# A change to a kernel

A Trainium2 kernel in Tile for eight cores. Each change is traced through the code before it is run; then its result is given, and at the end why.

## The inputs

From the reference program:

~~~python
D_MODEL = 4096
BATCH = 1
SEQ = 256
DEPTH = 1
CHUNK = 64
LEFT_CHUNKS = 8
BAND = LEFT_CHUNKS + 1
ATT_WIDTH = D_MODEL // 2
CONV_WIDTH = D_MODEL - ATT_WIDTH
N_HEADS = 16
HEAD_DIM = ATT_WIDTH // N_HEADS
MAX_REL = 256
CONV_K = 31
PLE_DIM = 256
EPS = 1e-6
NEG_INF = -1e30
IN_COLS = 4 * ATT_WIDTH + 3 * CONV_WIDTH
kernel_name = "hymba_chunked_attn_conformer_conv_block"
_drawn_inputs = setup_float32
def setup_float32(seed: int = 0) -> dict:
    key = jax.random.key(0)
    ks = jax.random.split(key, 20)
    n = jax.random.normal
    f = jnp.float32
    return {
        "x": n(ks[0], (BATCH, SEQ, D_MODEL), f),
        "p": n(ks[1], (DEPTH, BATCH, SEQ, PLE_DIM), f),
        "norm_in_g": 1.0 + 0.05 * n(ks[2], (DEPTH, D_MODEL), f),
        "w_in": n(ks[3], (DEPTH, D_MODEL, IN_COLS), f) * D_MODEL ** -0.5,
        "rel_table": 0.1 * n(ks[4], (DEPTH, N_HEADS, 2 * MAX_REL + 1), f),
        "w_dw": n(ks[5], (DEPTH, CONV_K, CONV_WIDTH), f) * CONV_K ** -0.5,
        "b_dw": 0.02 * n(ks[6], (DEPTH, CONV_WIDTH), f),
        "conv_ln_g": 1.0 + 0.05 * n(ks[7], (DEPTH, CONV_WIDTH), f),
        "conv_ln_b": 0.02 * n(ks[8], (DEPTH, CONV_WIDTH), f),
        "w_pw": n(ks[9], (DEPTH, CONV_WIDTH, CONV_WIDTH), f) * CONV_WIDTH ** -0.5,
        "b_pw": 0.02 * n(ks[10], (DEPTH, CONV_WIDTH), f),
        "attn_out_g": 1.0 + 0.05 * n(ks[11], (DEPTH, ATT_WIDTH), f),
        "conv_out_g": 1.0 + 0.05 * n(ks[12], (DEPTH, CONV_WIDTH), f),
        "w_out": n(ks[13], (DEPTH, D_MODEL, D_MODEL), f) * D_MODEL ** -0.5,
        "ple_norm_g": 1.0 + 0.05 * n(ks[14], (DEPTH, D_MODEL), f),
        "w_ple_gate": n(ks[15], (DEPTH, D_MODEL, D_MODEL), f) * D_MODEL ** -0.5,
        "b_ple_gate": 0.02 * n(ks[16], (DEPTH, D_MODEL), f),
        "w_ple": n(ks[17], (DEPTH, PLE_DIM, D_MODEL), f) * PLE_DIM ** -0.5,
        "final_g": 1.0 + 0.05 * n(ks[18], (D_MODEL,), f),
    }
def setup_float32(seed=0):
    import zlib
    import numpy as np
    out = dict(_drawn_inputs(seed))
    spreads = {}
    factors = {'b_dw': 3.814,
     'conv_ln_g': 2.827,
     'conv_ln_b': 8.0,
     'b_pw': 5.087,
     'attn_out_g': 3.434,
     'conv_out_g': 3.451,
     'ple_norm_g': 27.21,
     'b_ple_gate': 64.0}
    for name, (base, spread) in spreads.items():
        noise = np.random.default_rng([zlib.crc32(name.encode()), seed]).standard_normal(out[name].shape)
        drawn = base * np.exp(spread * noise) if base else spread * noise
        out[name] = __import__('jax').numpy.asarray(drawn.astype(out[name].dtype))
    for name, factor in factors.items():
        out[name] = (out[name] * factor).astype(out[name].dtype)
    return out
def setup_inputs():
    return {k: jnp.asarray(v).astype(jnp.bfloat16) for k, v in setup_float32(0).items()}
~~~

## The kernel

This version passes the check below.

~~~python
import concourse.bass as bass
import concourse.tile as tile
from concourse import mybir
from concourse.kernels.custom_comms.operand import DstId, remote_transfer
from concourse.libnrt import PhysicalAddress, get_dma_mask_from_physical, logical_to_physical_core_id
from concourse.masks import make_identity
BF = mybir.dt.bfloat16
F32 = mybir.dt.float32
AF = mybir.ActivationFunctionType
ALU = mybir.AluOpType
AX = mybir.AxisListType
ENG = mybir.EngineType
CORES = ("core_a", "core_b", "hbm")
EPS = 1e-6
NEG = -1e30
def input_shard_spec():
    return {
        "rel_table": (None, CORES, None),
        "w_dw": (None, None, CORES),
        "b_dw": (None, CORES),
        "conv_ln_g": (None, CORES),
        "conv_ln_b": (None, CORES),
        "w_pw": (None, None, CORES),
        "b_pw": (None, CORES),
        "attn_out_g": (None, CORES),
        "conv_out_g": (None, CORES),
        "w_out": (None, None, CORES),
        "ple_norm_g": (None, CORES),
        "w_ple_gate": (None, None, CORES),
        "b_ple_gate": (None, CORES),
        "w_ple": (None, None, CORES),
        "final_g": (CORES,),
    }
def kernel(tc: tile.TileContext, ins: dict, outs: list) -> None:
    nc = tc.nc
    out = outs[0]
    with (
        tc.sbuf_pool(name="const", bufs=1) as cp,
        tc.sbuf_pool(name="wgt", bufs=1) as wp,
        tc.sbuf_pool(name="work", bufs=1) as sb,
        tc.psum_pool(name="ps", bufs=1) as pp,
    ):
        _body(tc, nc, ins, out, cp, wp, sb, pp)
def _body(tc, nc, ins, out, cp, wp, sb, pp):
    x = ins["x"][0]
    w_in = ins["w_in"][0]
    def ct(shape, dt, name):
        return cp.tile(shape, dt, name=name, tag=name)
    def wt(shape, dt, name, tag=None, bufs=1):
        return sb.tile(shape, dt, name=name, tag=tag or name, bufs=bufs)
    def acc(name):
        return pp.tile([128, 512], F32, name=name, tag="acc", bufs=5)
    def trp(shape, dt, name):
        return pp.tile(shape, dt, name=name, tag="tr", bufs=3)
    def wchunk(shape, name):
        return wp.tile(shape, BF, name=name, tag="w", bufs=19)
    st_all = ct([128, 8, 4], F32, "st_all")
    s_full = ct([128, 8, 514], BF, "s_all")
    s_all = s_full[:, :, 0:512]
    ya_full = ct([128, 8, 522], BF, "ya_all")
    ya_all = ya_full[:, :, 0:516]
    yc_full = ct([128, 8, 522], BF, "yc_all")
    yc_all = yc_full[:, :, 0:516]
    xo = ct([128, 12 * 256 + 4], BF, "xo")
    xr = ct([128, 12 * 256 + 4], BF, "xr")
    h1_all = ct([128, 8, 514], BF, "h1_all")
    h_all = [s_full, h1_all]
    o_all = [ya_full[:], yc_full[:]]
    with (
        tc.manual_schedule(engines={ENG.PE, ENG.SP, ENG.DVE, ENG.Activation, ENG.Pool}),
        tc.collective(
            replica_groups=[list(range(8))],
            shared_outs=[t[:] for t in (xr, st_all, s_full, ya_full, yc_full, h1_all)],
            sems=12,
        ) as cc,
    ):
        def exchange(i, dst, src):
            inc = cc.remote_dma_broadcast_einops(
                dst[:].bitcast(mybir.dt.uint16) if dst.dtype == BF else dst[:], src[:].bitcast(mybir.dt.uint16) if src.dtype == BF else src[:], remote_sem=cc.sems[i], repeat="R p f -> S p R f"
            )
            cc.wait_inc(cc.sems[i], inc, acquire=[dst[:]])
        vec0 = ct([20, 128], BF, "vec0")
        warm = ct([128, 512], BF, "warm")
        nc.vector.memset(warm[:], 0.0)
        wps = acc("warm_ps")
        def warm_up(n):
            for _ in range(n):
                nc.tensor.matmul(wps[:], lhsT=warm[:, 0:128], rhs=warm[:], start=True, stop=True)
        warm_up(5)
        ident = ct([128, 128], BF, "ident")
        make_identity(nc, ident[:])
        xs, wa = [], []
        def load_x(ci):
            xc = wt([128, 2, 512], BF, f"xs{ci}", "xs", 5)
            cols = slice(ci * 512, ci * 512 + 512) if ci < 2 else bass.ds(own0 + (ci - 2) * 512, 512)
            (nc.scalar if ci < 2 else nc.sync).dma_start(out=xc[:], in_=x[:, cols].rearrange("(t p) k -> p t k", p=128))
            if ci == 0:
                nc.scalar.dma_start(out=vec0[0:8, :], in_=ins["norm_in_g"][0, 0:1024].rearrange("(a b) -> a b", b=128))
            xs.append(xc)
        def rows_of(ci):
            return ci * 512 if ci < 2 else own0 + (ci - 2) * 512 if ci < 5 else oth0 + (ci - 5) * 512
        def w_rows(ci, n, col):
            r = rows_of(ci)
            return w_in[slice(r, r + n) if ci < 2 else bass.ds(r, n), bass.ds(pid * 256 + col, 256)].rearrange("(c p) n -> p c n", p=128)
        def gate_dma(dma, behind):
            if behind is not None:
                tc.add_manual_dep(dma.ins, behind.ins.name, mybir.DependencyInfo(mybir.DependencyClass.Sync, mybir.DependencyReason.DATA),
                                  reason="the exchange goes first")
        def load_wa(ci, behind=None):
            wc = wchunk([128, 4, 512], f"wa{ci}")
            for g in range(2):
                if ci == 0:
                    for c in (2 * g, 2 * g + 1):
                        rows = w_in[c * 128:(c + 1) * 128, bass.ds(pid * 256 + 8192, 256)]
                        rows = bass.AP(rows.tensor, rows.offset, [rows.ap[0], [2048, 2], [1, 256]])
                        nc.sync.dma_start(out=wc[:, c, :].rearrange("p (g n) -> p g n", n=256), in_=rows)
                    continue
                if ci != 5:
                    gate_dma(nc.sync.dma_start(out=wc[:, :, g * 256:(g + 1) * 256], in_=w_rows(ci, 512, 8192 + 2048 * g)), None if g else behind)
            wa.append(wc)
            if ci == 5:
                load_wa5(0)
        def load_wa5(half, behind=None):
            for g in range(2):
                rows = w_in[bass.ds(rows_of(5) + half * 256, 256), bass.ds(pid * 256 + 8192 + 2048 * g, 256)]
                gate_dma(nc.sync.dma_start(out=wa[5][:, 2 * half:2 * half + 2, g * 256:(g + 1) * 256], in_=rows.rearrange("(c p) n -> p c n", p=128)),
                         None if g else behind)
        load_x(0)
        load_x(1)
        tanh0 = ct([128, 1], F32, "tanh0")
        nc.scalar.activation(tanh0[:], warm[:, 0:1], AF.Tanh)
        pid = nc.sync.partition_id()
        half = pid % 2
        own0 = half * 1536 + 1024
        oth0 = half * (-1536) + 2560
        for ci in range(5):
            if ci > 1:
                load_x(ci)
            if ci != 2:
                load_wa(ci if ci < 2 else ci - 1)
            if ci == 1:
                nc.sync.dma_start(out=vec0[8:20, :], in_=ins["norm_in_g"][0, bass.ds(own0, 1536)].rearrange("(a b) -> a b", b=128))
        load_wa(4)
        load_wa(5)
        omsg = [ct([128, 522], BF, f"omsg{t}") for t in range(2)]
        for m in omsg:
            nc.gpsimd.memset(m[:, 516:520].bitcast(F32), 0.0)
            nc.gpsimd.memset(m[:, 520:522].bitcast(F32), 4096 * EPS / 8)
        antid = ct([128, 128], BF, "antid")
        nc.gpsimd.memset(antid[:], 0.0)
        nc.gpsimd.affine_select(out=antid[:], in_=antid[:], compare_op=ALU.not_equal, fill=1.0,
                                base=-127, pattern=[[1, 128]], channel_multiplier=1)
        for t in (ya_full, yc_full):
            nc.gpsimd.memset(t[:, :, 516:522], 0.0)
        onesb = ct([128, 1], BF, "onesb")
        nc.vector.memset(onesb[:], 1.0)
        mhalf = ct([128, 2], F32, "mhalf")
        nc.vector.memset(mhalf[:], -0.5)
        vec1 = ct([78, 128], BF, "vec1")
        nc.gpsimd.dma_start(out=vec1[0:62, :], in_=ins["w_dw"][0].rearrange("k (j p) -> (k j) p", p=128))
        row = 62
        vrow = {}
        for nm in ("b_dw", "conv_ln_g", "conv_ln_b", "b_pw", "attn_out_g", "conv_out_g", "ple_norm_g"):
            n = ins[nm].shape[1] // 128
            nc.gpsimd.dma_start(out=vec1[row:row + n, :], in_=ins[nm][0].rearrange("(a b) -> a b", b=128))
            vrow[nm] = row
            row += n
        def load_in(name, base, behind=None, cs=range(4), tiles=None):
            tiles = [] if tiles is None else tiles
            for c in cs:
                t = wchunk([128, 8, 256], f"{name}{c}")
                for lo, ci in ((0, 4), (4, 5)) if c == 2 else ((0, 2 * c),):
                    n = 4 if c == 2 else 8
                    gate_dma(nc.sync.dma_start(out=t[:, lo:lo + n, :], in_=w_rows(ci, n * 128, base)), behind if c == cs[0] and lo == 0 else None)
                tiles.append(t)
            return lambda kt: tiles[kt // 8][:, kt % 8, :]
        def load_512(name, w, cs, behind=None):
            for c in cs:
                t = wchunk([128, 4, 512], f"{name}{c}")
                gate_dma(nc.sync.dma_start(out=t[:], in_=w[c * 512:(c + 1) * 512, :].rearrange("(c p) n -> p c n", p=128)), behind if c == cs[0] else None)
                big[name].append(t)
        def load_gate(side, cs, behind=None):
            for c in cs:
                if side == 0:
                    big["wg"].append(wchunk([128, 4, 512], f"wg{c}"))
                cols = slice(side * 256, side * 256 + 256)
                gate_dma(nc.sync.dma_start(out=big["wg"][c][:, :, cols], in_=ins["w_ple_gate"][0, c * 512:(c + 1) * 512, cols].rearrange("(c p) n -> p c n", p=128)),
                         behind if c == cs[0] else None)
        big = {"wo": [], "wg": []}
        wo = lambda kt: big["wo"][kt // 4][:, kt % 4, :]
        wg = lambda kt: big["wg"][kt // 4][:, kt % 4, :]
        xT = [ct([128, 256], BF, f"xT{k}") for k in range(8)]
        for part in (xo, xr):
            xT += [part[:, k * 256:(k + 1) * 256] for k in range(12)]
        ssq = ct([128, 2, 2], F32, "ssq")
        ssq_own = ct([128, 2, 3], F32, "ssq_own")
        gin = ct([128, 20], F32, "gin")
        def load_gin(lo, n):
            gin_ps = trp([128, 20], BF, f"gin_ps{lo}")
            nc.tensor.transpose(gin_ps[:, 0:lo + n], vec0[0:lo + n, :], ident[0:lo + n, 0:lo + n])
            nc.vector.tensor_copy(gin[:, lo:lo + n], gin_ps[:, lo:lo + n])
        def chip_of(arm):
            me = arm.logical % 8
            return me, [logical_to_physical_core_id(arm.logical - me + r, arm.node_id_4 & 1, trn_type="TRN2") for r in range(8)]
        def send_pair():
            u16 = mybir.dt.uint16
            for arm in tc.SwitchCoreId([ENG.Pool], n=256):
                me, chip = chip_of(arm)
                to = PhysicalAddress.from_phys(chip[me ^ 1])
                mask = get_dma_mask_from_physical(chip[me], chip[me ^ 1])
                assert mask == 0xffff
                cc.remote_dma_fused([remote_transfer(
                    dst_ids=[DstId(rid=to.rid, pnc=to.pnc)], dma_engine_mask=mask,
                    remote_sem=cc.sems[9].sem, src=xo[:].bitcast(u16), dst=xr[:].bitcast(u16))])
            cc.wait_inc(cc.sems[9], 16, acquire=[xr[:]])
        def xpose(kt):
            ci, q = kt // 4, kt % 4
            if kt in (0, 8):
                load_gin(kt, 12 if kt else 8)
            tp = trp([128, 256], BF, f"xtp{kt}") if kt < 3 or kt > 7 and kt % 4 < 3 else pp.tile([128, 256], BF, name=f"xtp{kt}", tag="acc", bufs=5)
            for t in range(2):
                nc.tensor.transpose(tp[:, t * 128:(t + 1) * 128], xs[ci][:, t, q * 128:(q + 1) * 128], ident[:])
            to = xT[kt][:] if kt < 8 else xT[kt]
            if kt in (1, 3, 5, 7, 9, 11, 13, 15):
                nc.scalar.activation(to, tp[:], AF.Copy, scale=gin[:, kt:kt + 1])
            else:
                nc.vector.tensor_scalar(out=to, in0=tp[:], scalar1=gin[:, kt:kt + 1], scalar2=None, op0=ALU.mult)
        def squares(ci):
            dst, at = (ssq, ci) if ci < 2 else (ssq_own, ci - 2)
            for t in range(2):
                jk = wt([128, 512], BF, f"sqj{ci}_{t}", "sqv" if ci in (1, 3) else "sqj", 1 if ci in (1, 3) else 2)
                if ci in (1, 3):
                    nc.vector.tensor_tensor_reduce(out=jk[:], in0=xs[ci][:, t, :], in1=xs[ci][:, t, :], scale=1.0, scalar=0.0,
                                                   op0=ALU.mult, op1=ALU.add, accum_out=dst[:, t, at:at + 1])
                else:
                    nc.scalar.activation(jk[:], xs[ci][:, t, :], AF.Square, accum_out=dst[:, t, at:at + 1])
        def rsqrt_cols(name, ssum, n, width=2):
            ms = wt([128, width], F32, name + "_ms")
            nc.vector.tensor_scalar(out=ms[:], in0=ssum, scalar1=1.0 / n, scalar2=EPS, op0=ALU.mult, op1=ALU.add)
            r = wt([128, width], F32, name)
            nc.gpsimd.tensor_tensor(out=r[:], in0=ms[:], in1=mhalf[:, 0:width], op=ALU.pow)
            return r
        def bcast_prep(name, r, w):
            r2 = wt([128, 2, w], BF, name + "_2")
            nc.vector.tensor_copy(r2[:, 0, :], r[:])
            nc.vector.tensor_tensor(out=r2[:, 1, :], in0=r[:], in1=r2[:, 0, :], op=ALU.subtract)
            wide = wt([128, 2 * w, 128], BF, name + "_w")
            nc.vector.tensor_copy(wide[:], r2[:].rearrange("p a b -> p (a b)").unsqueeze(2).broadcast_to([128, 2 * w, 128]))
            return wide
        def bcast_rows(ps, wide, w):
            for i in range(w):
                for part in range(2):
                    nc.tensor.matmul(ps[:, i * 128:(i + 1) * 128], lhsT=wide[:, part * w + i, :], rhs=ident[:],
                                     start=(part == 0), stop=(part == 1))
        hank = [ct([128, 256], BF, f"hank{h}") for h in range(2)]
        p_sb = ct([128, 2, 256], BF, "p_sb")
        b_bc = ct([128, 512], BF, "b_bc")
        gf_bc = ct([128, 512], BF, "gf_bc")
        def load_small():
            for h in range(2):
                base = ins["rel_table"][0, h:h + 1, 129:385]
                ap = bass.AP(base.tensor, base.offset, [[1, 128], [1, 256]])
                nc.sync.dma_start(out=hank[h][:], in_=ap)
            nc.sync.dma_start(out=p_sb[:], in_=ins["p"][0, 0].rearrange("(t p) k -> p t k", p=128))
            nc.sync.dma_start(out=b_bc[:], in_=ins["b_ple_gate"][0:1, :].broadcast_to([128, 512]))
            nc.sync.dma_start(out=gf_bc[:], in_=ins["final_g"][:].unsqueeze(0).broadcast_to([128, 512]))
        w = {}
        XT = lambda k: xT[k][:] if k < 8 else xT[k]
        def break_loads():
            w["q"] = load_in("wq", 0)
            w["k"] = load_in("wk", 2048)
            w["v"] = load_in("wv", 4096)
            w["za"] = load_in("wza", 6144)
            load_small()
            w["zc0"] = wchunk([128, 8, 256], "wzc0")
            nc.sync.dma_start(out=w["zc0"][:, 0:4, :], in_=w_rows(0, 512, 12288))
        ag = []
        def ag_mm(k, half=None):
            for i in range(4) if half is None else (2 * half, 2 * half + 1):
                nc.tensor.matmul(ag[i][:, 0:256], lhsT=wa[k // 4][:, k % 4, i * 128:(i + 1) * 128], rhs=XT(k),
                                 start=(k == 0), stop=(k == 31))
        def ag_chunk(ci):
            for half in range(2):
                for kt in range(4 * ci, 4 * ci + 4):
                    ag_mm(kt, half)
        for kt in range(8):
            xpose(kt)
        ag += [acc(f"ag{i}") for i in range(4)]
        squares(0)
        squares(1)
        for kt in range(4):
            ag_mm(kt)
        for kt in range(4, 8):
            ag_mm(kt, 0)
        for kt in range(4, 7):
            ag_mm(kt, 1)
        for kt in range(8, 16):
            xpose(kt)
            if kt == 11:
                ag_mm(7, 1)
        squares(2)
        squares(3)
        for kt in range(8, 12):
            ag_mm(kt, 0)
        ag_mm(8, 1)
        ag_mm(9, 1)
        for kt in range(16, 20):
            xpose(kt)
            if kt == 18:
                ag_mm(10, 1)
        ag_mm(11, 1)
        squares(4)
        last = nc.vector.tensor_reduce(out=xo[:, 3072:3076].bitcast(F32), in_=ssq_own[:], axis=AX.X, op=ALU.add)
        send_pair()
        load_wa5(1, last)
        for ci in range(6, 8):
            load_wa(ci)
        break_loads()
        ag_chunk(3)
        ag_chunk(4)
        for kt in range(20, 32):
            if kt == 24:
                sx = wt([128, 2], F32, "sx")
                nc.vector.tensor_reduce(out=sx[:], in_=ssq[:], axis=AX.X, op=ALU.add)
                for part in (xo, xr):
                    nc.vector.tensor_tensor(out=sx[:], in0=sx[:], in1=part[:, 3072:3076].bitcast(F32), op=ALU.add)
                rx = rsqrt_cols("rx", sx[:], 4096)
                rows_x = bcast_prep("rbx", rx, 2)
            ag_mm(kt)
        wq, wk, wv, wza = w["q"], w["k"], w["v"], w["za"]
        vec_ps = trp([128, 78], BF, "vec_ps")
        nc.tensor.transpose(vec_ps[:], vec1[:], ident[0:78, 0:78])
        vec = ct([128, 78], F32, "vec")
        nc.vector.tensor_copy(vec[:], vec_ps[:])
        hv = ct([128, 4], F32, "hv")
        r0 = vrow["conv_ln_g"]
        nc.vector.tensor_scalar(out=hv[:], in0=vec[:, r0:r0 + 4], scalar1=0.5, scalar2=None, op0=ALU.mult)
        def vcol(nm, j):
            return vec[:, vrow[nm] + j:vrow[nm] + j + 1]
        def proj_T(name, w, j, ps=None, kts=range(32)):
            ps = ps or acc(name)
            for kt in kts:
                nc.tensor.matmul(ps[:, 0:256], lhsT=w(kt)[:, j * 128:(j + 1) * 128], rhs=XT(kt), start=(kt == 0), stop=(kt == 31))
            return ps
        qT, kT, v = [], [], []
        q0 = proj_T("q0", wq, 0, kts=range(6))
        rb_ps = trp([128, 256], F32, "rb_ps")
        bcast_rows(rb_ps, rows_x, 2)
        rb = ct([128, 256], F32, "rb")
        nc.vector.tensor_copy(rb[:], rb_ps[:])
        upad = ct([128, 2, 286], F32, "upad")
        nc.gpsimd.memset(upad[:, :, 0:30], 0.0)
        for j in (1, 0):
            gh = wt([128, 256], F32, f"gh{j}", "f1", 5)
            nc.vector.scalar_tensor_tensor(out=gh[:], in0=ag[2 + j][:, 0:256], scalar=0.5, in1=rb[:], op0=ALU.mult, op1=ALU.mult)
            th = wt([128, 256], F32, f"gth{j}", "th", 2)
            nc.scalar.activation(th[:], gh[:], AF.Tanh)
            ah = wt([128, 256], F32, f"ah{j}", "f1", 5)
            nc.vector.scalar_tensor_tensor(out=ah[:], in0=ag[j][:, 0:256], scalar=0.5, in1=rb[:], op0=ALU.mult, op1=ALU.mult)
            nc.vector.scalar_tensor_tensor(out=upad[:, j, 30:286], in0=th[:], scalar=1.0, in1=ah[:], op0=ALU.add, op1=ALU.mult)
        cacc = ct([128, 2, 256], F32, "cacc")
        cpool = ct([128, 256], F32, "cpool")
        ub = ct([128, 2, 256], BF, "ub")
        usq = ct([128, 2, 256], BF, "usq")
        cextra = ct([128, 256], F32, "cextra")
        cpool2 = ct([128, 256], F32, "cpool2")
        chains = [(0, cacc[:, 0, :], list(range(16))), (1, cacc[:, 1, :], list(range(11))), (0, cextra[:], list(range(16, 31)))]
        taps = []
        for i in range(16):
            for j, dst, ks in chains:
                if i < len(ks):
                    taps.append((j, dst, ks[i], i == 0))
        def run_taps(n):
            for j, dst, k, first in [taps.pop(0) for _ in range(min(n, len(taps)))]:
                src = upad[:, j, k:k + 256]
                w = vec[:, 2 * k + j:2 * k + j + 1]
                if k == 0:
                    nc.vector.tensor_scalar(out=dst, in0=src, scalar1=w, scalar2=vcol("b_dw", j), op0=ALU.mult, op1=ALU.add)
                elif first:
                    nc.vector.tensor_scalar(out=dst, in0=src, scalar1=w, scalar2=None, op0=ALU.mult)
                else:
                    nc.vector.scalar_tensor_tensor(out=dst, in0=src, scalar=w, in1=dst, op0=ALU.mult, op1=ALU.add)
        for k in range(11, 31):
            dst = cpool2 if k % 2 else cpool
            pr = dst if k < 13 else wt([128, 256], F32, f"pr{k}", "pr", 3)
            nc.scalar.activation(pr[:], upad[:, 1, k:k + 256], AF.Copy, scale=vec[:, 2 * k + 1:2 * k + 2])
            if k >= 13:
                nc.gpsimd.tensor_tensor(out=dst[:], in0=dst[:], in1=pr[:], op=ALU.add)
        nc.gpsimd.tensor_tensor(out=cpool[:], in0=cpool[:], in1=cpool2[:], op=ALU.add)
        run_taps(5)
        proj_T("q0", wq, 0, q0, range(6, 20))
        q1 = proj_T("q1", wq, 1, None, range(16))
        for j, (ps, kts) in enumerate(((q0, range(20, 32)), (q1, range(16, 32)))):
            proj_T(f"q{j}", wq, j, ps, kts)
            t = ct([128, 256], BF, f"qT{j}")
            nc.vector.scalar_tensor_tensor(out=t[:], in0=ps[:, 0:256], scalar=128 ** -0.5, in1=rb[:], op0=ALU.mult, op1=ALU.mult)
            qT.append(t)
            run_taps(11)
        for j in range(2):
            ps = proj_T(f"k{j}", wk, j)
            t = ct([128, 256], BF, f"kT{j}")
            nc.vector.tensor_tensor(out=t[:], in0=ps[:, 0:256], in1=rb[:], op=ALU.mult)
            kT.append(t)
            run_taps(11)
        run_taps(100)
        nc.gpsimd.tensor_tensor(out=cacc[:, 1, :], in0=cacc[:, 1, :], in1=cpool[:], op=ALU.add)
        nc.scalar.copy(ub[:, 1, :], cacc[:, 1, :])
        nc.scalar.activation(usq[:, 1, :], cacc[:, 1, :], AF.Square)
        nc.vector.tensor_tensor(out=cacc[:, 0, :], in0=cacc[:, 0, :], in1=cextra[:], op=ALU.add)
        nc.vector.tensor_copy(ub[:, 0, :], cacc[:, 0, :])
        nc.scalar.activation(usq[:, 0, :], cacc[:, 0, :], AF.Square)
        def v_mm(t, ps, kts):
            for kt in kts:
                nc.tensor.matmul(ps[:, 0:256], lhsT=XT(kt)[:, t * 128:(t + 1) * 128], rhs=wv(kt), start=(kt == 0), stop=(kt == 31))
        def v_out(t, ps):
            vt = ct([128, 256], BF, f"v{t}")
            nc.scalar.activation(vt[:], ps[:, 0:256], AF.Copy, scale=rx[:, t:t + 1])
            v.append(vt)
        vps = [acc("v0"), acc("v1")]
        v_mm(0, vps[0], range(32))
        v_mm(1, vps[1], range(19))
        st_ps = trp([128, 4], F32, "st_ps")
        for t in range(2):
            for i, src in enumerate((ub, usq)):
                for j in range(2):
                    nc.tensor.matmul(st_ps[:, 2 * i + t:2 * i + t + 1], lhsT=src[:, j, t * 128:(t + 1) * 128], rhs=onesb[:],
                                     start=(j == 0), stop=(j == 1))
        st = ct([128, 4], F32, "st")
        for h in range(2):
            nc.gpsimd.memset(hank[h][0:64, 0:64], NEG)
        stcopy = nc.vector.tensor_copy(st[:], st_ps[:])
        exchange(0, st_all, st)
        gate_dma(nc.sync.dma_start(out=w["zc0"][:, 4:8, :], in_=w_rows(1, 512, 12288)), stcopy)
        wzc = load_in("wzc", 12288, None, range(1, 4), [w["zc0"]])
        wpw_t = []
        wpw = lambda kt: wpw_t[kt // 8][:, kt % 8, :]
        for c in range(2):
            t = wchunk([128, 8, 256], f"wpw{c}")
            nc.sync.dma_start(out=t[:], in_=ins["w_pw"][0, c * 1024:(c + 1) * 1024, :].rearrange("(c p) n -> p c n", p=128))
            wpw_t.append(t)
        v_mm(1, vps[1], range(19, 32))
        v_out(0, vps[0])
        v_out(1, vps[1])
        pT_ps = trp([128, 512], BF, "pT_ps")
        for c in range(2):
            for t in range(2):
                nc.tensor.transpose(pT_ps[:, c * 256 + t * 128:c * 256 + (t + 1) * 128], p_sb[:, t, c * 128:(c + 1) * 128], ident[:])
        pT = ct([128, 512], BF, "pT")
        nc.scalar.copy(pT[:], pT_ps[:])
        tot = wt([128, 4], F32, "lntot")
        nc.vector.tensor_reduce(out=tot[:], in_=st_all[:].rearrange("p r c -> p c r"), axis=AX.X, op=ALU.add)
        mean = wt([128, 2], F32, "lnmean")
        nc.vector.tensor_scalar(out=mean[:], in0=tot[:, 0:2], scalar1=1.0 / 2048, scalar2=None, op0=ALU.mult)
        nmsq = wt([128, 2], F32, "lnnmsq")
        nc.vector.scalar_tensor_tensor(out=nmsq[:], in0=mean[:], scalar=-2048.0, in1=mean[:], op0=ALU.mult, op1=ALU.mult)
        vs = wt([128, 2], F32, "lnvs")
        nc.vector.tensor_tensor(out=vs[:], in0=tot[:, 2:4], in1=nmsq[:], op=ALU.add)
        nc.vector.tensor_scalar(out=vs[:], in0=vs[:], scalar1=0.0, scalar2=None, op0=ALU.max)
        ms = wt([128, 2], F32, "rl_ms")
        nc.vector.tensor_scalar(out=ms[:], in0=vs[:], scalar1=1.0 / 2048, scalar2=EPS, op0=ALU.mult, op1=ALU.add)
        rl = wt([128, 4], F32, "rl")
        nc.gpsimd.tensor_tensor(out=rl[:, 0:2], in0=ms[:], in1=mhalf[:, 0:2], op=ALU.pow)
        nc.vector.scalar_tensor_tensor(out=rl[:, 2:4], in0=mean[:], scalar=-1.0, in1=rl[:, 0:2], op0=ALU.mult, op1=ALU.mult)
        rows_l = bcast_prep("rbl", rl, 4)
        P, sps, nms = {}, {}, {}
        for h in range(2):
            for t in range(2):
                n = 128 * (t + 1)
                sp = acc(f"s{h}{t}")
                nc.tensor.matmul(sp[:, 0:n], lhsT=qT[h][:, t * 128:(t + 1) * 128], rhs=kT[h][:, 0:n], start=True, stop=False)
                if t == 1:
                    nc.tensor.matmul(sp[:, 0:128], lhsT=hank[h][:, 128:256], rhs=antid[:], start=False, stop=False)
                nc.tensor.matmul(sp[:, n - 128:n], lhsT=hank[h][:, 0:128], rhs=antid[:], start=False, stop=True)
                nm = wt([128, 1], F32, f"nm{h}{t}", "nm", 4)
                nc.vector.tensor_reduce(out=nm[:], in_=sp[:, 0:n], axis=AX.X, op=ALU.max, negate=True)
                sps[h, t], nms[h, t] = sp, nm
        pes, sms = {}, {}
        for h in range(2):
            for t in range(2):
                n = 128 * (t + 1)
                pe = wt([128, 256], BF, f"pe{h}{t}", "pe", 4)
                sm = wt([128, 1], F32, f"sm{h}{t}", "sm", 4)
                nc.scalar.activation(pe[:, 0:n], sps[h, t][:, 0:n], AF.Exp, bias=nms[h, t][:], accum_out=sm[:])
                pes[h, t], sms[h, t] = pe, sm
        def normalize():
            for h in range(2):
                for t in range(2):
                    n = 128 * (t + 1)
                    rs = wt([128, 1], F32, f"rs{h}{t}", "rs", 4)
                    nc.vector.reciprocal(rs[:], sms[h, t][:])
                    pn = wt([128, 256], BF, f"pn{h}{t}", "pn", 4)
                    nc.vector.tensor_scalar(out=pn[:, 0:n], in0=pes[h, t][:, 0:n], scalar1=rs[:], scalar2=None, op0=ALU.mult)
                    P[h, t] = pn
        def gated_z(name, w, j, g, between=None):
            if between is None:
                ps = proj_T(f"{name}{j}", w, j)
            else:
                ps = proj_T(f"{name}{j}", w, j, None, range(16))
                between()
                proj_T(f"{name}{j}", w, j, ps, range(16, 32))
            zh = wt([128, 256], F32, f"{name}zh{j}", "f1", 5)
            nc.vector.scalar_tensor_tensor(out=zh[:], in0=ps[:, 0:256], scalar=0.5, in1=rb[:], op0=ALU.mult, op1=ALU.mult)
            th = wt([128, 256], F32, f"{name}th{j}", "th", 2)
            nc.scalar.activation(th[:], zh[:], AF.Tanh)
            zg = wt([128, 256], F32, f"{name}zg{j}", "f1", 5)
            nc.vector.tensor_scalar(out=zg[:], in0=zh[:], scalar1=vcol(g, j), scalar2=None, op0=ALU.mult)
            z = ct([128, 256], F32, f"{name}z{j}")
            nc.vector.scalar_tensor_tensor(out=z[:], in0=th[:], scalar=1.0, in1=zg[:], op0=ALU.add, op1=ALU.mult)
            return z
        def out_message(name, pairs, dst_all, slot, z, bias):
            msg = ct([128, 516], BF, f"msg_{name}")
            sq = wt([128, 512], BF, f"sq_{name}")
            for j, ps in enumerate(pairs):
                cs = slice(j * 256, (j + 1) * 256)
                if bias is None:
                    nc.scalar.activation(sq[:, cs], ps[:, 0:256], AF.Square)
                    nc.vector.tensor_tensor(out=msg[:, cs], in0=ps[:, 0:256], in1=z[j][:], op=ALU.mult)
                else:
                    nc.scalar.activation(sq[:, cs], ps[:, 0:256], AF.Square, bias=vcol(bias, j))
                    nc.vector.scalar_tensor_tensor(out=msg[:, cs], in0=ps[:, 0:256], scalar=vcol(bias, j), in1=z[j][:], op0=ALU.add, op1=ALU.mult)
            return msg, sq
        def send_message(name, msg, sq, dst_all, slot):
            sp = trp([128, 2], F32, f"sps_{name}")
            for t in range(2):
                for j in range(2):
                    nc.tensor.matmul(sp[:, t:t + 1], lhsT=sq[:, j * 256 + t * 128:j * 256 + (t + 1) * 128], rhs=onesb[:],
                                     start=(j == 0), stop=(j == 1))
            done = nc.vector.tensor_copy(msg[:, 512:516].bitcast(F32), sp[:])
            exchange(slot, dst_all, msg)
            return done
        def layer_norm():
            ln_ps = trp([128, 512], F32, "ln_ps")
            bcast_rows(ln_ps, rows_l, 4)
            s_loc = ct([128, 512], BF, "s_loc")
            for j in range(2):
                un = wt([128, 256], F32, f"un{j}", "f1", 5)
                nc.vector.tensor_tensor(out=un[:], in0=cacc[:, j, :], in1=ln_ps[:, 0:256], op=ALU.mult)
                un2 = wt([128, 256], F32, f"uns{j}", "f1", 5)
                nc.vector.tensor_tensor(out=un2[:], in0=un[:], in1=ln_ps[:, 256:512], op=ALU.add)
                vh = wt([128, 256], F32, f"vh{j}", "f1", 5)
                nc.vector.tensor_scalar(out=vh[:], in0=un2[:], scalar1=hv[:, j:j + 1], scalar2=hv[:, 2 + j:3 + j], op0=ALU.mult, op1=ALU.add)
                th = wt([128, 256], F32, f"lth{j}", "th", 2)
                nc.scalar.activation(th[:], vh[:], AF.Tanh)
                sdone = nc.vector.scalar_tensor_tensor(out=s_loc[:, j * 256:(j + 1) * 256], in0=th[:], scalar=1.0, in1=vh[:], op0=ALU.add, op1=ALU.mult)
            exchange(1, s_all, s_loc)
            load_512("wo", ins["w_out"][0], range(4), sdone)
            normalize()
        za = [gated_z("za", wza, 0, "attn_out_g", layer_norm)]
        PT = {}
        def transpose_P():
            for h in range(2):
                tp = trp([128, 384], BF, f"ptp{h}")
                nc.tensor.transpose(tp[:, 0:128], P[h, 0][:, 0:128], ident[:])
                nc.tensor.transpose(tp[:, 128:256], P[h, 1][:, 0:128], ident[:])
                nc.tensor.transpose(tp[:, 256:384], P[h, 1][:, 128:256], ident[:])
                t_ = wt([128, 384], BF, f"pt{h}", "pt", 2)
                nc.scalar.copy(t_[:], tp[:])
                PT[h] = t_
        za.append(gated_z("za", wza, 1, "attn_out_g"))
        transpose_P()
        O, am = [], []
        def attend():
            for h in range(2):
                ps = acc(f"o{h}")
                vh_ = [v[k][:, h * 128:(h + 1) * 128] for k in range(2)]
                nc.tensor.matmul(ps[:, 0:128], lhsT=vh_[0], rhs=PT[h][:, 0:128], start=True, stop=True)
                nc.tensor.matmul(ps[:, 128:256], lhsT=vh_[0], rhs=PT[h][:, 128:256], start=True, stop=False)
                nc.tensor.matmul(ps[:, 128:256], lhsT=vh_[1], rhs=PT[h][:, 256:384], start=False, stop=True)
                O.append(ps)
            am.extend(out_message("a", O, ya_all, 2, za, None))
        zc = [gated_z("zc", wzc, 0, "conv_out_g", attend)]
        amsg, asq = am
        adone = send_message("a", amsg, asq, ya_all, 2)
        load_512("wo", ins["w_out"][0], range(4, 6), behind=adone)
        xloc = ct([128, 2, 512], BF, "xloc")
        nc.sync.dma_start(out=xloc[:], in_=x[:, bass.ds(pid * 512, 512)].rearrange("(t p) k -> p t k", p=128))
        load_512("wo", ins["w_out"][0], range(6, 7))
        zc.append(gated_z("zc", wzc, 1, "conv_out_g"))
        C = []
        for j in range(2):
            ps = acc(f"pw{j}")
            for kt in range(16):
                nc.tensor.matmul(ps[:, 0:256], lhsT=wpw(kt)[:, j * 128:(j + 1) * 128], rhs=s_all[:, kt // 2, (kt % 2) * 256:(kt % 2 + 1) * 256],
                                 start=(kt == 0), stop=(kt == 15))
            C.append(ps)
        cmsg, csq = out_message("c", C, yc_all, 3, zc, "b_pw")
        def out_proj(name, src, t, k0, ps=None, kts=range(16)):
            ps = ps or acc(name)
            for kt in kts:
                o = (kt % 2) * 256 + t * 128
                nc.tensor.matmul(ps[:], lhsT=src[:, kt // 2, o:o + 128], rhs=wo(k0 + kt), start=(kt == 0), stop=(kt == 15))
            return ps
        def msg_rstd(name, src):
            s = wt([128, 2], F32, name + "_s")
            nc.vector.tensor_reduce(out=s[:], in_=src[:, :, 512:516].bitcast(F32).rearrange("p r c -> p c r"), axis=AX.X, op=ALU.add)
            return rsqrt_cols(name, s[:], 2048)
        ra = msg_rstd("ra", ya_all)
        PA0 = out_proj("pa0", ya_all, 0, 0, kts=range(4))
        cdone = send_message("c", cmsg, csq, yc_all, 3)
        load_512("wo", ins["w_out"][0], range(7, 8), behind=cdone)
        wple = ct([128, 2, 512], BF, "wple")
        nc.sync.dma_start(out=wple[:], in_=ins["w_ple"][0].rearrange("(c p) n -> p c n", p=128))
        load_gate(0, range(6))
        out_proj("pa0", ya_all, 0, 0, PA0, range(4, 16))
        PA1 = out_proj("pa1", ya_all, 1, 0, kts=range(8))
        rc = msg_rstd("rc", yc_all)
        hb, hmsg = [], []
        def h_first(t, PA):
            t1 = wt([128, 512], F32, f"h1_{t}", "big", 2)
            nc.vector.scalar_tensor_tensor(out=t1[:], in0=PA[:], scalar=ra[:, t:t + 1], in1=xloc[:, t, :], op0=ALU.mult, op1=ALU.add)
            return t1
        def h_second(t, PC, t1):
            b = ct([128, 512], BF, f"hb{t}")
            nc.vector.scalar_tensor_tensor(out=b[:], in0=PC[:], scalar=rc[:, t:t + 1], in1=t1[:], op0=ALU.mult, op1=ALU.add)
            hb.append(b)
            m = ct([128, 514], BF, f"hmsg{t}")
            jk = wt([128, 512], BF, f"hj{t}", "sqj", 2)
            nc.scalar.activation(jk[:], b[:], AF.Square, accum_out=m[:, 512:514].bitcast(F32))
            hmsg.append(m)
        def h_send(t):
            tp = trp([128, 512], BF, f"htp{t}")
            for j in range(4):
                cs = slice(j * 128, (j + 1) * 128)
                nc.tensor.transpose(tp[:, cs], hb[t][:, cs], ident[:])
            r0 = vrow["ple_norm_g"]
            nc.vector.tensor_tensor(out=hmsg[t][:, 0:256].rearrange("p (j n) -> p j n", n=128), in0=tp[:, 0:256].rearrange("p (j n) -> p j n", n=128),
                                           in1=vec[:, r0:r0 + 2].unsqueeze(2).broadcast_to([128, 2, 128]), op=ALU.mult)
            for j in range(2, 4):
                cs = slice(j * 128, (j + 1) * 128)
                last = nc.scalar.activation(hmsg[t][:, cs], tp[:, cs], AF.Copy, scale=vcol("ple_norm_g", j))
            exchange(4 + t, h_all[t], hmsg[t])
            return last
        t10 = h_first(0, PA0)
        PC0 = out_proj("pc0", yc_all, 0, 16)
        h_second(0, PC0, t10)
        out_proj("pa1", ya_all, 1, 0, PA1, range(8, 13))
        hdone = h_send(0)
        load_gate(0, range(6, 8), hdone)
        load_gate(1, range(2))
        out_proj("pa1", ya_all, 1, 0, PA1, range(13, 16))
        t11 = h_first(1, PA1)
        PC1 = out_proj("pc1", yc_all, 1, 16)
        h_second(1, PC1, t11)
        ple, ple_ps = [], []
        for t in range(2):
            ps = acc(f"ple{t}")
            for c in range(2):
                nc.tensor.matmul(ps[:], lhsT=pT[:, c * 256 + t * 128:c * 256 + (t + 1) * 128], rhs=wple[:, c, :], start=(c == 0), stop=(c == 1))
            ple_ps.append(ps)
        hdone = h_send(1)
        for t in range(2):
            e = ct([128, 512], F32, f"ple{t}")
            nc.scalar.activation(e[:], ple_ps[t][:], AF.Copy, scale=0.5)
            ple.append(e)
        def gate_mm(t, cs, ps, kts, started=False):
            for kt in kts:
                j = kt % 4
                nc.tensor.matmul(ps, lhsT=h_all[t][:, kt // 4, j * 128:(j + 1) * 128], rhs=wg(kt)[:, cs],
                                 start=(kt == 0 and not started), stop=(kt == 31))
        def fold_bias(rh):
            rhh = wt([128, 1], F32, "rhh")
            nc.vector.tensor_scalar(out=rhh[:], in0=rh[:], scalar1=0.5, scalar2=None, op0=ALU.mult)
            inv = wt([128, 1], F32, "inv")
            nc.vector.reciprocal(inv[:], rh[:])
            parts = wt([128, 2], BF, "invp")
            nc.vector.tensor_copy(parts[:, 0:1], inv[:])
            nc.vector.tensor_tensor(out=parts[:, 1:2], in0=inv[:], in1=parts[:, 0:1], op=ALU.subtract)
            return rhh, parts
        def start_block(ps, cs, parts):
            tp = trp([2, 128], BF, "invt")
            nc.tensor.transpose(tp[:], parts[:], ident[:])
            rows = wt([2, 128], BF, "invr")
            nc.vector.tensor_copy(rows[:], tp[:])
            return lambda: nc.tensor.matmul(ps[:, 0:cs.stop - cs.start], lhsT=rows[:], rhs=b_bc[0:2, cs], start=True, stop=False)
        def rh_of(t):
            s = wt([128, 1], F32, f"rh{t}_s")
            nc.vector.tensor_reduce(out=s[:], in_=h_all[t][:, :, 512:514].bitcast(F32).rearrange("p r c -> p c r"), axis=AX.X, op=ALU.add)
            return rsqrt_cols(f"rh{t}", s[:], 4096, 1)
        cols = [[slice(0, 256), slice(256, 512)], [slice(0, 128), slice(128, 256), slice(256, 384), slice(384, 512)]]
        def gate_steps(t, c, ps, rh, folded=False):
            cs = cols[t][c]
            w = cs.stop - cs.start
            n = f"{t}{c}"
            m = omsg[t]
            th = wt([128, 256], F32, f"gt{n}", "th", 2)
            if folded:
                nc.scalar.activation(th[:, 0:w], ps[:, 0:w], AF.Tanh, scale=rh[:])
            else:
                gp = wt([128, 256], F32, f"gp{n}", "f1", 5)
                nc.vector.scalar_tensor_tensor(out=gp[:, 0:w], in0=ps[:, 0:w], scalar=rh[:], in1=b_bc[:, cs], op0=ALU.mult, op1=ALU.add)
                nc.scalar.activation(th[:, 0:w], gp[:, 0:w], AF.Tanh, scale=0.5)
            yield
            t2 = wt([128, 256], F32, f"t2{n}", "f1", 5)
            nc.vector.scalar_tensor_tensor(out=t2[:, 0:w], in0=th[:, 0:w], scalar=1.0, in1=ple[t][:, cs], op0=ALU.add, op1=ALU.mult)
            h2 = wt([128, 256], F32, f"h2{n}", "f1", 5)
            nc.vector.tensor_tensor(out=h2[:, 0:w], in0=t2[:, 0:w], in1=hb[t][:, cs], op=ALU.add)
            yield
            jk = wt([128, 512], BF, f"oj{n}", "sqj", 2)
            nc.scalar.activation(jk[:, 0:w], h2[:, 0:w], AF.Square, accum_out=m[:, 512 + 2 * c:514 + 2 * c].bitcast(F32))
            yield
            nc.vector.scalar_tensor_tensor(out=m[:, cs], in0=h2[:, 0:w], scalar=64.0, in1=gf_bc[:, cs], op0=ALU.mult, op1=ALU.mult)
        def gate(t, c, ps, rh):
            for _ in gate_steps(t, c, ps, rh):
                pass
        def send_out(t, parts):
            dst, src = o_all[t].bitcast(mybir.dt.uint16), omsg[t][:].bitcast(mybir.dt.uint16)
            for arm in tc.SwitchCoreId([ENG.Pool], n=256):
                me, chip = chip_of(arm)
                to = PhysicalAddress.from_phys(chip[0])
                for lo, hi, slot in parts:
                    if me:
                        mask = get_dma_mask_from_physical(chip[me], chip[0])
                        cc.remote_dma_fused([remote_transfer(
                            dst_ids=[DstId(rid=to.rid, pnc=to.pnc)], dma_engine_mask=mask,
                            remote_sem=cc.sems[slot].sem, src=src[:, lo:hi], dst=dst[:, me, lo:hi])],
                            local_sem=None if hi == parts[-1][1] else cc.sems[10])
                    else:
                        nc.gpsimd.tensor_copy(dst[:, 0, lo:hi], src[:, lo:hi])
                        arrivals = sum(bin(get_dma_mask_from_physical(c, chip[0])).count("1") for c in chip[1:])
                        cc.wait_inc(cc.sems[slot], arrivals, acquire=[o_all[t][:, :, lo:hi]])
                if me and len(parts) > 1:
                    cc.wait_inc(cc.sems[10], bin(mask).count("1") * (len(parts) - 1), acquire_for_writing=[src[:, 0:parts[-1][0]]], block_collective=True)
        def final_rstd(t):
            s = wt([128, 1], F32, f"rf{t}_s")
            nc.vector.tensor_reduce(out=s[:], in_=o_all[t][:, :, 512:522].bitcast(F32), axis=AX.XY, op=ALU.add)
            r = wt([128, 1], F32, f"rf{t}")
            nc.gpsimd.tensor_tensor(out=r[:], in0=s[:], in1=mhalf[:, 0:1], op=ALU.pow)
            return r
        def final_store(t, rf, eng, r0, nr):
            ob = wchunk([128, 4, 512], f"ob{t}_{r0}")
            dst, src = ob[:, 0:nr, :], o_all[t][:, r0:r0 + nr, 0:512]
            if eng == "a":
                nc.scalar.activation(dst, src, AF.Copy, scale=rf[:])
            else:
                (nc.vector if eng == "v" else nc.gpsimd).tensor_scalar(out=dst, in0=src, scalar1=rf[:], scalar2=None, op0=ALU.mult)
            nc.sync.dma_start(out=out[0, t * 128:(t + 1) * 128, r0 * 512:(r0 + nr) * 512], in_=dst, cond=(pid == 0))
        G = {(t, c): acc(f"g{t}{c}") for t, c in ((0, 0), (0, 1), (1, 0), (1, 1))}
        def gate_block(t, c, kts=range(32), lo=0, hi=None):
            cs = cols[t][c]
            hi = cs.stop - cs.start if hi is None else hi
            gate_mm(t, slice(cs.start + lo, cs.start + hi), G[t, c][:, lo:hi], kts, (t, c) == (1, 3))
        load_gate(1, range(2, 8), hdone)
        rh0 = rh_of(0)
        gate_block(0, 0)
        gate(0, 0, G[0, 0], rh0)
        rh1 = rh_of(1)
        rhh1, parts1 = fold_bias(rh1)
        gate_block(0, 1, range(8))
        gate_block(1, 0)
        gate(1, 0, G[1, 0], rh1)
        gate_block(0, 1, range(8, 28))
        gate_block(1, 1, range(6))
        gate_block(0, 1, range(28, 32))
        gate(0, 1, G[0, 1], rh0)
        send_out(0, [(0, 522, 6)])
        G[1, 2], G[1, 3] = acc("g12"), acc("g13")
        start13 = start_block(G[1, 3], cols[1][3], parts1)
        gate_block(1, 1, range(6, 32))
        gate(1, 1, G[1, 1], rh1)
        send_out(1, [(0, 256, 7)])
        gate_block(1, 2)
        b12 = gate_steps(1, 2, G[1, 2], rh1)
        next(b12)
        next(b12)
        rf0 = final_rstd(0)
        next(b12)
        next(b12, None)
        start13()
        gate_block(1, 3)
        b13 = gate_steps(1, 3, G[1, 3], rhh1, True)
        next(b13)
        final_store(0, rf0, "a", 0, 1)
        for _ in b13:
            pass
        send_out(1, [(256, 384, 8), (384, 522, 11)])
        final_store(0, rf0, "v", 1, 2)
        final_store(0, rf0, "v", 3, 2)
        final_store(0, rf0, "v", 5, 2)
        final_store(0, rf0, "a", 7, 1)
        rf1 = final_rstd(1)
        final_store(1, rf1, "v", 0, 1)
        final_store(1, rf1, "v", 1, 2)
        final_store(1, rf1, "a", 3, 2)
        final_store(1, rf1, "v", 5, 2)
        final_store(1, rf1, "v", 7, 1)
~~~

## The check

Each version is built for the chip and then run in the instruction-level simulator with its race detector on. The run must end, and the outputs must be finite and agree with the reference within bounds. A version can fail by a data race, a semaphore race, a deadlock, NaN or inf, wrong values, a read of memory that it has not written, or a refusal by the build. The simulator fills memory that was never written with NaN and refuses most reads of bytes that still belong to an earlier tile. Tile gives a tile its slot at its first write; tiles of one tag take their slots in the order in which the code first writes them, while other ready work may be reordered; a deadlock over slots is found when the kernel is built. The race detector takes semaphore waits and drains, with what follows from them, as order. Queue order serves between TensorE's matmuls and transposes, except in the row-tile case below; on another engine it does not order a compute instruction's write after an earlier compute instruction's read, whatever the distance. It also counts as data races, when nothing orders them, two engines on one PSUM bank and 32-partition quadrant, reads included; two matmuls from different row tiles of one tiling mode into one bank and quadrant; and two Pool instructions in which different Q7 cores both read or both write the same 16 partitions, the cores being counted from each operand's start partition. A wait on an engine's compute instruction covers its earlier compute instructions. Most reads of SBUF or PSUM bytes last written under another tensor's name are refused, padding included.

## Change 1, to the kernel above

~~~diff
--- before.py
+++ after.py
@@ -71,7 +71,7 @@
         tc.collective(
             replica_groups=[list(range(8))],
             shared_outs=[t[:] for t in (xr, st_all, s_full, ya_full, yc_full, h1_all)],
-            sems=12,
+            sems=13,
         ) as cc,
     ):
         def exchange(i, dst, src):
@@ -702,24 +702,25 @@
         def gate(t, c, ps, rh):
             for _ in gate_steps(t, c, ps, rh):
                 pass
-        def send_out(t, parts):
+        sent = {}
+        def send_out(t, lo, hi, slot, last=False):
             dst, src = o_all[t].bitcast(mybir.dt.uint16), omsg[t][:].bitcast(mybir.dt.uint16)
             for arm in tc.SwitchCoreId([ENG.Pool], n=256):
                 me, chip = chip_of(arm)
                 to = PhysicalAddress.from_phys(chip[0])
-                for lo, hi, slot in parts:
-                    if me:
-                        mask = get_dma_mask_from_physical(chip[me], chip[0])
-                        cc.remote_dma_fused([remote_transfer(
-                            dst_ids=[DstId(rid=to.rid, pnc=to.pnc)], dma_engine_mask=mask,
-                            remote_sem=cc.sems[slot].sem, src=src[:, lo:hi], dst=dst[:, me, lo:hi])],
-                            local_sem=None if hi == parts[-1][1] else cc.sems[10])
-                    else:
-                        nc.gpsimd.tensor_copy(dst[:, 0, lo:hi], src[:, lo:hi])
-                        arrivals = sum(bin(get_dma_mask_from_physical(c, chip[0])).count("1") for c in chip[1:])
-                        cc.wait_inc(cc.sems[slot], arrivals, acquire=[o_all[t][:, :, lo:hi]])
-                if me and len(parts) > 1:
-                    cc.wait_inc(cc.sems[10], bin(mask).count("1") * (len(parts) - 1), acquire_for_writing=[src[:, 0:parts[-1][0]]], block_collective=True)
+                if me:
+                    mask = get_dma_mask_from_physical(chip[me], chip[0])
+                    cc.remote_dma_fused([remote_transfer(
+                        dst_ids=[DstId(rid=to.rid, pnc=to.pnc)], dma_engine_mask=mask,
+                        remote_sem=cc.sems[slot].sem, src=src[:, lo:hi], dst=dst[:, me, lo:hi])],
+                        local_sem=None if last else cc.sems[10])
+                    if last:
+                        cc.wait_inc(cc.sems[10], bin(mask).count("1") * len(sent), acquire_for_writing=[m[:].bitcast(mybir.dt.uint16) for m in omsg], block_collective=True)
+                else:
+                    nc.gpsimd.tensor_copy(dst[:, 0, lo:hi], src[:, lo:hi])
+                    arrivals = sum(bin(get_dma_mask_from_physical(c, chip[0])).count("1") for c in chip[1:])
+                    cc.wait_inc(cc.sems[slot], arrivals, acquire=[o_all[t][:, :, lo:hi]])
+            sent[slot] = True
         def final_rstd(t):
             s = wt([128, 1], F32, f"rf{t}_s")
             nc.vector.tensor_reduce(out=s[:], in_=o_all[t][:, :, 512:522].bitcast(F32), axis=AX.XY, op=ALU.add)
@@ -744,6 +745,7 @@
         gate_block(0, 0)
         gate(0, 0, G[0, 0], rh0)
         rh1 = rh_of(1)
+        send_out(0, 0, 256, 12)
         rhh1, parts1 = fold_bias(rh1)
         gate_block(0, 1, range(8))
         gate_block(1, 0)
@@ -752,12 +754,12 @@
         gate_block(1, 1, range(6))
         gate_block(0, 1, range(28, 32))
         gate(0, 1, G[0, 1], rh0)
-        send_out(0, [(0, 522, 6)])
+        send_out(0, 256, 522, 6)
         G[1, 2], G[1, 3] = acc("g12"), acc("g13")
         start13 = start_block(G[1, 3], cols[1][3], parts1)
         gate_block(1, 1, range(6, 32))
         gate(1, 1, G[1, 1], rh1)
-        send_out(1, [(0, 256, 7)])
+        send_out(1, 0, 256, 7)
         gate_block(1, 2)
         b12 = gate_steps(1, 2, G[1, 2], rh1)
         next(b12)
@@ -765,15 +767,16 @@
         rf0 = final_rstd(0)
         next(b12)
         next(b12, None)
+        send_out(1, 256, 384, 8)
         start13()
         gate_block(1, 3)
         b13 = gate_steps(1, 3, G[1, 3], rhh1, True)
+        final_store(0, rf0, "v", 1, 2)
         next(b13)
         final_store(0, rf0, "a", 0, 1)
         for _ in b13:
             pass
-        send_out(1, [(256, 384, 8), (384, 522, 11)])
-        final_store(0, rf0, "v", 1, 2)
+        send_out(1, 384, 522, 11, True)
         final_store(0, rf0, "v", 3, 2)
         final_store(0, rf0, "v", 5, 2)
         final_store(0, rf0, "a", 7, 1)
~~~

### Trace

1. The hunks in order.
 - `sems=12` becomes `sems=13`, so index 12 exists.
 - `send_out` is rewritten to one part per call `(t, lo, hi, slot, last)`. It touches `omsg`, `o_all`, `cc.sems[slot]` and `cc.sems[10]`, and a Python dict `sent` counts earlier sends.
 - A new call `send_out(0, 0, 256, 12)` comes after `rh1 = rh_of(1)`.
 - `send_out(0, [(0, 522, 6)])` becomes `send_out(0, 256, 522, 6)`.
 - The slot 7 call keeps its range. Slot 8 (256:384) moves before `start13()`. Slot 11 (384:522) goes alone, with `last=True`.
 - `final_store(0, rf0, "v", 1, 2)` moves ahead of the first `next(b13)`.

2. Indices and names. Slots 0 to 5 serve the exchanges and 9 serves `send_pair`. Slots 6, 7, 8, 11 and 12 serve outputs, and 10 is local. The highest, 12, is legal with 13 semaphores, and none is shared between two remote uses. In the non-zero arms `mask` is set before it is used. The comprehension `for m in omsg` yields [128, 522] BF tiles, and their bitcast to uint16 keeps the width.

3. Do the pieces cover every column once? For t=0: 0:256 and 256:522. For t=1: 0:256, 256:384 and 384:522. The statistic columns 512:522 travel only in the last piece of each t. `final_rstd(0)` reads 512:522, which slot 6 acquires. The stores read 0:512, which slots 12 and 6 acquire together. No column is lost.

4. Is each piece written before it is sent?
 - `gate(0, 0, ...)` runs all of `gate_steps`, ending with `m[:, cs]` for 0:256, and its call precedes `send_out(0, 0, 256, 12)`.
 - For slot 8, `b12` has three yields. Two `next` calls finish `t2` and `h2`, the third writes the square sum, and `next(b12, None)` writes `m[:, 256:384]`. The send follows that.
 - For slot 11, `for _ in b13` finishes 384:512 and 518:520. Column pairs 516:520 and 520:522 of `omsg` hold the early memsets or later sums.
 All bytes are written under `omsg`.

5. Is a piece overwritten while its DMA still reads it, since slots 12, 6, 7 and 8 now wait only at the end? After slot 12, writes to `omsg[0]` go to 256:512 and 514:516. After slot 7, writes to `omsg[1]` go to 256:512 and 516:520. After slot 8 they go to 384:512 and 518:520. Each range is disjoint from every range already sent: slot 12 stops at 256, and `gate(0, 0)` put its sum in 512:514 before that send but outside its bytes. No write meets a pending read.

6. `sems[10]` by hand. On a non-zero core the sends with slots 12, 6, 7 and 8 give `local_sem=cc.sems[10]`, each adding the mask's bit count. `sent[slot] = True` stands after the arm loop, so every arm of the last call sees `len(sent)` = 4. With 16 bits the wait is 64, against 4 × 16 = 64 increments. The last DMA has `local_sem=None` and adds nothing there. The Trainium skill's DMA page warns that two DMAs in flight on one semaphore can let a partial wait pass early. Here the only wait asks for the full sum, which no subset reaches. Core 0 neither increments nor waits on it.

7. Does `acquire_for_writing` over both whole `omsg` tiles cause trouble, since it includes 384:522 of the last send? No instruction writes `omsg` afterwards, so an early release would expose no write. The earlier form also acquired 0:384, which contained the slot 7 range sent with `local_sem=None`. The helper's internals are not printed; the visible lines show no later writer.

8. The early remote write is the serious question. Slot 12 lets another core write `ya_full[:, me, 0:256]` on core 0, where `ya_full` is `ya_all`, which the PE reads for PA0 and PA1. PA0 ends before `h_send(0)`, but `out_proj("pa1", ..., range(13, 16))` is issued after `h_send(0)`. Data for `gate(0, 0)` needs only `h_all[0]`, so the gate's operands alone would not protect those three matmuls, which read rows 6 and 7.

9. What else precedes the send? `rh_of(1)` reduces `h_all[1]` on VectorE, then `rsqrt_cols` issues `nc.gpsimd.tensor_tensor(... op=ALU.pow)` on Pool. That pow waits for VectorE's `ms`, which follows arrival of all eight `h1_all` messages. Core 0's message is `hmsg[1]`, made from `hb[1]`, from `t11`, which reads PA1 after kt = 15. The skill's PSUM page calls the GpSimdE queue strict FIFO, so the send behind that pow is issued after its wait is met. The chain runs from core 0's PE read through VectorE, the broadcast, the remote VectorE and the remote Pool to the DMA. `ra`'s read of `ya_all` is earlier still. The placement after `rh1` closes the overlap.

10. The same question for `yc_full`: slots 7, 8 and 11 target it. Its last readers, PC1 and `rc`, precede `hmsg[1]`, and every t=1 send needs `h_all[1]` for its gate. Slot 8 moving earlier stays behind that.

11. Core 0's own arm: `nc.gpsimd.tensor_copy(dst[:, 0, lo:hi], src[:, lo:hi])` works SBUF to SBUF in uint16 from partition 0, which is legal for Pool. Successive copies share the same Q7 partition split and have disjoint columns. Its reads of `ya_full` by the PE are local and tracked. If its slot 12 wait stalls Pool, remote senders need only core 0's h messages, already issued. No cycle forms.

12. The moved store. On core 0, `ob0_1` on VectorE waits for slots 12 and 6. Other cores reach those sends without needing later work from core 0. Tag `w` has 46 weight chunks before the stores. The ten `ob` tiles reuse slots of chunks 27 to 36 (last wzc, wpw, wo0 to wo6), all long consumed. Allocation and first write swap together for `ob0_1` and `ob0_0`, with no reader waiting between. On other cores the read finds old but written ya data, and `cond=(pid == 0)` skips the store.

13. Weighing. No fault emerged. The riskiest new access is the slot 12 remote write into core 0's `ya_full`, closed by the Pool pow in `rh1 = rh_of(1)`; next is the shared `sems[10]`, closed by the full-sum wait. Residual doubt lies in unprinted collective helpers. The forecast is a pass.

Verdict before the run: it passes the check (chance of passing: 80 in 100).

### Result

The version passed the check.

## Why change 1 passed

A near version failed with a data race:

~~~text
concourse.bass_interp.WorkerRaceCondition: Worker process crashed during simulation: 1 (exit code 1)
Worker 1 raised bass_rust.RaceCondition: Multi-core race on ya_all_108: prior op issued by core 0, current op issued by core 7 (detected on core 0)
WRITE(ya_all_108) without proper synchronization with prior op READ(ya_all_108) which is core 0 PE instruction #1265, but this WRITE is only synchronized with core 0 PE instructions through #1262.
Prior Instruction I-4638 :  PE Ldweights in=[dt.bfloat16@ya_all_108_set+3782:[[4176, 128], [1, 128]]] tile_size=(128, 128) tile_position=(0, 0)  layer=timed_kernel
[cut]
~~~

From that version to this one:

~~~diff
--- before.py
+++ after.py
@@ -745,6 +745,6 @@
         gate_block(0, 0)
         gate(0, 0, G[0, 0], rh0)
+        rh1 = rh_of(1)
         send_out(0, 0, 256, 12)
-        rh1 = rh_of(1)
         rhh1, parts1 = fold_bias(rh1)
         gate_block(0, 1, range(8))
~~~

The place most easily broken is the first early push, `send_out(0, 0, 256, 12)`: other cores write `ya_full` on core 0, which PA1 may still have to read. Of core 0's h messages, `gate(0, 0, G[0, 0], rh0)` needs only the one in `h_all[0]`. Core 0 sends that slot 4 message in `h_send(0)`, yet `range(13, 16)` of PA1 is issued after it.

The near version sent before `rh1 = rh_of(1)`. Core 7's write was ordered only through core 0 PE instruction #1262, which leaves the read by #1265 unordered. Its offset 3782 is 7 × 522 + 128: row 7, t=1, kt=14, in PA1's last group and in the 0:256 that core 7 writes.

Here `rh1 = rh_of(1)` comes first. Its Pool pow waits on VectorE's reduction of `h_all[1]`, which needs core 0's `hmsg[1]`; that comes from `hb[1]`, from `t11`, after all of PA1. The `cc.wait_inc` in `exchange` holds no engine by itself; the reduction waits because it reads `h_all[1]`, which is named in `acquire=`. The send stands behind that pow on Pool, which the Trainium skill's PSUM page calls strict FIFO. The rule is the message's: a remote write must be synchronized with the prior read. The code supplies the chain.

Before change 1 the first output push followed `gate(1, 0, G[1, 0], rh1)` and the same pow. The near version's hazard on a chip was not run.

The trace in hindsight. The forecast was right. Steps 8 and 9 decided it: step 8 named the three PA1 matmuls left uncovered by `h_all[0]`, and step 9 found the pow that covers them. The near run's message lands on one of them, kt=14. Recounted: with 16 mask bits, 4 × 16 = 64 for `sems[10]`; 46 `w` chunks and ten `ob` tiles, three yields, rows 6 and 7. Step 8 is too wide: of its three matmuls only kt=14 reads columns that slot 12 writes, since kt=13 and kt=15 read 384:512. Step 6's last sentence holds for core 0's arm alone: the join pads core 0's count for `sems[10]` up to the other arms', and the end of the kernel waits for every announced count. Neither changes the forecast. Step 6's 16 mask bits rest on an unprinted helper, though both sides use the same mask; steps 7 and 13 also left helper internals open. The pass settles these for the simulator only.

To carry over. When a push into a buffer reused on another core moves earlier, find the last remote read of the old contents and check that a message made after that read is waited for, on the sender's queue, ahead of the push; the data dependence of the payload may cover only part of the reads.
